# A change to a kernel

A Trainium2 kernel in Tile. Each change is traced through the code before it is run; then its result is given, and at the end why.

## The inputs

From the reference program:

~~~python
D_MODEL = 1024
BATCH = 1
SEQ = 512
DEPTH = 2
DEC_BATCH = 1
DEC_SEQ = 256
PAST_LEN = 128
N_MIXERS = 2
N_FOURIER_LAYERS = (DEPTH + 1) // 2
N_GDN_LAYERS = DEPTH // 2
FNET_GROUP_DIM = 128
FNET_GROUPS = D_MODEL // FNET_GROUP_DIM
GDN_HEAD_DIM = 128
GDN_HEADS = D_MODEL // GDN_HEAD_DIM
GDN_QK_DIM = GDN_HEADS * GDN_HEAD_DIM
GDN_V_DIM = GDN_HEADS * GDN_HEAD_DIM
GDN_QKV_DIM = 2 * GDN_QK_DIM + GDN_V_DIM
GDN_PROJ_DIM = GDN_QKV_DIM + GDN_V_DIM + 4 * GDN_HEADS
CONV_K = 5
CHUNK = 64
FFN_DIM = ((8 * D_MODEL + 3 * 256 - 1) // (3 * 256)) * 256
EPS = 1e-6
kernel_name = 'hybrid_fnet_gdn_adaln_encoder'
_drawn_inputs = setup_inputs
def setup_inputs(seed: int = 0) -> dict:
    key = jax.random.key(seed)
    ks = jax.random.split(key, 24)
    D = D_MODEL
    def nrm(k, shape, scale):
        return jax.random.normal(k, shape, jnp.float32) * scale
    dt = jnp.exp(jax.random.uniform(ks[13], (N_GDN_LAYERS, 2, GDN_HEADS), jnp.float32,
                                    minval=math.log(1e-3), maxval=math.log(1e-1)))
    return {
        'x_prompt': nrm(ks[0], (BATCH, SEQ, D), 1.0),
        'x_sample': nrm(ks[1], (DEC_BATCH, DEC_SEQ, D), 1.0),
        'c_prompt': nrm(ks[2], (BATCH, D), 1.0),
        'c_sample': nrm(ks[3], (DEC_BATCH, D), 1.0),
        'ada_w': nrm(ks[4], (DEPTH, D, 6 * D), 0.5 * D ** -0.5),
        'ada_b': nrm(ks[5], (DEPTH, 6 * D), 0.02),
        'norm_mix_g': 1.0 + nrm(ks[6], (DEPTH, D), 0.02),
        'norm_ffn_g': 1.0 + nrm(ks[7], (DEPTH, D), 0.02),
        'fnet_w': nrm(ks[8], (N_FOURIER_LAYERS, D, D), D ** -0.5),
        'fnet_b': nrm(ks[9], (N_FOURIER_LAYERS, D), 0.02),
        'gdn_w_in': nrm(ks[10], (N_GDN_LAYERS, D, GDN_PROJ_DIM), D ** -0.5),
        'gdn_conv_w': nrm(ks[11], (N_GDN_LAYERS, CONV_K, GDN_QKV_DIM), CONV_K ** -0.5),
        'gdn_a_log': jnp.log(jax.random.uniform(ks[12], (N_GDN_LAYERS, 2, GDN_HEADS), jnp.float32,
                                                minval=1.0, maxval=16.0)),
        'gdn_dt_bias': dt + jnp.log(-jnp.expm1(-dt)),
        'gdn_norm_g': 1.0 + nrm(ks[14], (N_GDN_LAYERS, GDN_HEAD_DIM), 0.02),
        'gdn_w_out': nrm(ks[15], (N_GDN_LAYERS, GDN_V_DIM, D), GDN_V_DIM ** -0.5),
        'ffn_w_gu': nrm(ks[16], (DEPTH, D, 2 * FFN_DIM), D ** -0.5),
        'ffn_w_down': nrm(ks[17], (DEPTH, FFN_DIM, D), FFN_DIM ** -0.5),
        'final_ada_w': nrm(ks[18], (D, 2 * D), 0.5 * D ** -0.5),
        'final_ada_b': nrm(ks[19], (2 * D,), 0.02),
        'final_norm_g': 1.0 + nrm(ks[20], (D,), 0.02),
    }
def setup_inputs(seed=0):
    import zlib
    import numpy as np
    out = dict(_drawn_inputs(seed))
    spreads = {}
    factors = {'norm_mix_g': 7.861,
     'norm_ffn_g': 7.021,
     'fnet_b': 8.0,
     'gdn_norm_g': 25.971,
     'final_norm_g': 9.345,
     'final_ada_b': 2.966}
    for name, (base, spread) in spreads.items():
        noise = np.random.default_rng([zlib.crc32(name.encode()), seed]).standard_normal(out[name].shape)
        drawn = base * np.exp(spread * noise) if base else spread * noise
        out[name] = __import__('jax').numpy.asarray(drawn.astype(out[name].dtype))
    for name, factor in factors.items():
        out[name] = (out[name] * factor).astype(out[name].dtype)
    return out
~~~

## The kernel

This version passes the check below. Parts that the changes do not touch are left out, as marked.

~~~python
import math
from contextlib import ExitStack
import numpy as np
import concourse.bass as bass
import concourse.tile as tile
from concourse import mybir
from concourse._compat import with_exitstack
F32 = mybir.dt.float32
F32R = mybir.dt.float32r
AF = mybir.ActivationFunctionType
ALU = mybir.AluOpType
AX = mybir.AxisListType
PSUM = bass.MemoryType.PSUM
DRAM = bass.MemoryType.DRAM
P = 128
D = 1024
KC = D // P
S0, S1 = 512, 256
T = S0 + S1
NT = T // P
SEGS = ((0, S0), (S0, S1))
FFN = 2816
HC = FFN // P
H = 8
EPS = 1e-6
PARTS = ((0, 8), (8, 7), (15, 7))
NEV0, NEV1 = S0 // 4 + 1, S1 // 4 + 1
BASE = 16
LEVELS = (16, 32, 64)
UN = (P + 1) * P
LANES = NT * P // BASE
LSTEP = BASE * (P + 1)
NEGBIG = -1e30
HOP = 1200.0
LEAD = 6000.0
_TAB = {}
def _tables():
    cols = {}
    parts = []
    def add(name, a):
        cols[name] = (sum(p.shape[1] for p in parts), a.shape[1])
        parts.append(a.astype(np.float32))
    i = np.arange(P)
    ph = 2 * np.pi * ((i[:, None] * i[None, :]) % P) / P
    add("cosd", np.cos(ph))
    add("sind", np.sin(ph))
    for g, s in ((0, S0), (1, S1)):
        sc = 1.0 / math.sqrt(s * P)
        for kt in range(s // 2 // P):
            t = kt * P + i
            for par in (0, 1):
                cs = np.arange(par, s // 2 + 1, 2)
                ss = np.arange(par if par else 2, s // 2, 2)
                a = 2 * np.pi * ((t[:, None] * cs[None, :]) % s) / s
                b = 2 * np.pi * ((t[:, None] * ss[None, :]) % s) / s
                add(f"seq{g}_{kt}_{par}", np.concatenate([np.cos(a) * sc, np.sin(b) * sc], 1))
    fcols = sum(p.shape[1] for p in parts)
    tri = np.triu(np.ones((P, P)))
    add("tri", tri)
    add("trl", tri.T)
    for b in LEVELS:
        add(f"L{b}", (((i[:, None] // (2 * b)) == (i[None, :] // (2 * b))) & ((i[:, None] // b) != (i[None, :] // b))))
    for b in LEVELS:
        even = ((i // b) % 2 == 0)[:, None]
        add(f"A{b}", np.where(even, tri, tri.T))
        add(f"B{b}", np.where(even, tri.T, tri))
    e16 = np.zeros((P, BASE * BASE))
    e16[:] = np.eye(BASE).reshape(1, -1)
    add("eye16", e16)
    tab = np.concatenate(parts, 1)
    _TAB.update(cols=cols, fcols=fcols, tab=np.ascontiguousarray(tab), n=tab.shape[1])
_tables()
COLS = _TAB["cols"]
FCOLS = _TAB["fcols"]
GCOLS = _TAB["n"] - FCOLS
DBG = {}
@with_exitstack
# ... lines 78 to 81 left out
):
    nc = tc.nc
    V, A_, G = nc.vector, nc.scalar, nc.gpsimd
    const = ctx.enter_context(tc.tile_pool(name="const", reuse_waits="tile", bufs=1))
    wpool = ctx.enter_context(tc.tile_pool(name="wpool", reuse_waits="tile", bufs=2))
    hpool = ctx.enter_context(tc.tile_pool(name="hpool", reuse_waits="tile", bufs=1))
    dram = ctx.enter_context(tc.tile_pool(name="dram", reuse_waits="tile", bufs=1, space=DRAM))
    def dbg(name, tiles):
        if name in DBG:
            for c, t in enumerate(tiles):
                nc.sync.dma_start(DBG[name][c], t)
    ident = const.tile([P, P], F32, name="ident")
    nc.sync.dma_start(ident, ident_d)
    ones = const.tile([P, P], F32, name="ones")
    V.memset(ones, 1.0)
    eps = const.tile([P, 1], F32, name="eps")
    V.memset(eps, EPS)
    lnq = const.tile([P, 1], F32, name="lnq")
    V.memset(lnq, -0.5 * math.log(P))
    def mm(out, lhsT, rhs, start=True, stop=True, **kw):
        nc.tensor.matmul(out, lhsT, rhs, start=start, stop=stop, **kw)
    def ln_exp_tables(after):
        with tc.issue_after(after.ins):
            return nc.scalar.preload_act_table_set("natural_log_exp_and_others")
    def load_block(w2d, k0, kc, m0):
        stg = wpool.tile([P, KC, P], F32, name="stg", bufs=2)
        nc.sync.dma_start(stg[:, :kc, :], w2d[k0 * P : (k0 + kc) * P, m0 : m0 + P].rearrange("(k p) n -> p k n", p=P))
        wh = wpool.tile([P, KC, P], F32R, name="wh")
        with tc.high_priority():
            A_.copy(wh[:, :kc, :], stg[:, :kc, :])
        wl = wpool.tile([P, KC, P], F32R, name="wl")
        with tc.high_priority():
            V.tensor_tensor(wl[:, :kc, :], stg[:, :kc, :], wh[:, :kc, :].bitcast(F32), ALU.subtract)
        return wh, wl
    def product(pool, w, ah, al, kc, tick=None):
        wh, wl = w
        out = []
        for g, (lo, ln) in enumerate(SEGS):
            ps = pool.tile([P, ln], F32, name=f"pr{g}", bufs=2 - g if pool.name == "ppr1" else None)
            for k in range(kc):
                for n, (a, b) in enumerate(((wh, ah), (wh, al), (wl, ah))):
                    mm(ps, a[:, k, :], b[k][:, lo : lo + ln], start=(k == 0 and n == 0), stop=(k == kc - 1 and n == 2))
                if tick:
                    tick(ln * 3 * 0.425)
            out.append(ps)
        return out
    def split_to(ah, al, src, eng=None):
        A_.copy(ah, src)
        (eng or V).tensor_tensor(al, src, ah.bitcast(F32), ALU.subtract)
    hh = [hpool.tile([P, T], F32R, name=f"hh{c}") for c in range(KC)]
    hl = [hpool.tile([P, T], F32R, name=f"hl{c}") for c in range(KC)]
    modT = const.tile([P, 14, KC, 2], F32, name="modT")
    biasT = const.tile([P, 14 * KC], F32, name="biasT")
    gT = const.tile([P, 50], F32, name="gT")
    cwT = const.tile([P, 120], F32, name="cwT")
    csT = const.tile([P, KC, 32], F32, name="csT")
    amod = const.tile([P, 5, KC, 2], F32, name="amod")
    def setup(ps_sm, wk):
        c16 = wk.tile([16, P], F32, name="c16")
# ... lines 141 to 143 left out
        rows = wk.tile([P, P], F32, name="rows")
        nc.sync.dma_start(rows[0:96, :], ada_b.rearrange("l (s p) -> (l s) p", p=P))
        nc.sync.dma_start(rows[96:112, :], final_ada_b.rearrange("(s p) -> s p", p=P))
        rows2 = wk.tile([P, P], F32, name="rows2")
# ... lines 148 to 152 left out
        rows3 = wk.tile([P, P], F32, name="rows3")
        nc.sync.dma_start(rows3[0:120, :], gdn_conv_w.rearrange("l d (s p) -> (l d s) p", p=P))
        V.memset(csT, 0.0)
        pt = ps_sm.tile([P, 512], F32, name="sm")
# ... lines 157 to 164 left out
    def ada(s, ps_sm, apool):
        w2d, c0 = (ada_w[s // 6], (s % 6) * D) if s < 12 else (final_ada_w, (s - 12) * D)
        ps = ps_sm.tile([P, 512], F32, name="sm")
        for k in range(KC):
            at = apool.tile([P, D], F32, name="at", bufs=3)
# ... lines 170 to 173 left out
        av = apool.tile([P, 256], F32, name="av", bufs=1)
        V.tensor_copy(av, ps[:, 0:256])
        pt = ps_sm.tile([P, 512], F32, name="sm")
# ... lines 177 to 184 left out
    SH, SC = (0, 3, 6, 9, 12), (1, 4, 7, 10, 13)
    GATE = (2, 5, 8, 11)
    GOFF = (0, 16, 8, 24, 32)
    def make_amod(n):
        V.scalar_tensor_tensor(amod[:, n], modT[:, SC[n]], 1.0,
                               gT[:, GOFF[n] : GOFF[n] + KC].unsqueeze(2).to_broadcast([P, KC, 2]), ALU.add, ALU.mult)
    def rms_scale(xs, psp, wk, load):
        acc = None
        for c in range(KC):
            sq = wk.tile([P, T], F32, name="sq", bufs=3)
# ... lines 195 to 199 left out
        rs = wk.tile([P, T], F32, name="rs", bufs=1)
        if load:
            ins = ln_exp_tables(ins)
        for g, (lo, ln) in enumerate(SEGS):
            ps = psp.tile([P, ln], F32, name=f"pr{g}")
# ... lines 205 to 209 left out
    def modulated(n, c, x, rs, wk):
        t = wk.tile([P, T], F32, name="nt", bufs=2)
        for g, (lo, ln) in enumerate(SEGS):
            V.scalar_tensor_tensor(t[:, lo : lo + ln], x[:, lo : lo + ln], amod[:, n, c, g : g + 1], rs[:, lo : lo + ln],
                                   ALU.mult, ALU.mult)
        return t
    def norm_h(n, xs, psp, wk, load=True):
        make_amod(n)
        rs = rms_scale(xs, psp, wk, load)
        for c in range(KC):
            t = modulated(n, c, xs[c], rs, wk)
            for g, (lo, ln) in enumerate(SEGS):
                sh = modT[:, SH[n], c, g : g + 1]
                A_.activation(hh[c][:, lo : lo + ln], t[:, lo : lo + ln], AF.Identity, bias=sh)
                V.scalar_tensor_tensor(hl[c][:, lo : lo + ln], t[:, lo : lo + ln], sh, hh[c][:, lo : lo + ln].bitcast(F32),
                                       ALU.add, ALU.subtract)
    def residual(x, ps, gate, m):
        for g, (lo, ln) in enumerate(SEGS):
            V.scalar_tensor_tensor(x[:, lo : lo + ln], ps[g], modT[:, gate, m, g : g + 1], x[:, lo : lo + ln],
                                   ALU.mult, ALU.add)
    def ffn(l, xs, psp, wk, between):
        wgu, wdn = ffn_w_gu[l], ffn_w_down[l]
        for c0, cn in PARTS:
            gh, gl = [], []
            for i in range(cn):
                m = c0 + i
                pg = product(psp, load_block(wgu, 0, KC, m * P), hh, hl, KC)
                sg = wk.tile([P, T], F32, name="sg", bufs=2)
# ... lines 238 to 242 left out
                ah = wk.tile([P, T], F32R, name=f"gh{i}", bufs=1)
                al = wk.tile([P, T], F32R, name=f"gl{i}", bufs=1)
# ... lines 245 to 252 left out
    xd = dram.tile([KC, P, T], F32, name="xd")
    with ExitStack() as l0:
        xpool = l0.enter_context(tc.tile_pool(name="xpool0", reuse_waits="tile", bufs=1))
        xs = [xpool.tile([P, T], F32, name=f"x{c}") for c in range(KC)]
        apool = l0.enter_context(tc.tile_pool(name="apool", reuse_waits="tile", bufs=1))
        psm = l0.enter_context(tc.tile_pool(name="psm0", reuse_waits="tile", bufs=2, space=PSUM))
        with ExitStack() as fs:
            pbig = fs.enter_context(tc.tile_pool(name="pbig0", reuse_waits="tile", bufs=3, space=PSUM))
            fp = fs.enter_context(tc.tile_pool(name="fp", reuse_waits="tile", bufs=1))
            wk = fs.enter_context(tc.tile_pool(name="fwk", reuse_waits="tile", bufs=2))
            xt = fp.tile([P, NT, D], F32, name="xt")
# ... lines 264 to 266 left out
            ftab = fp.tile([P, FCOLS], F32, name="ftab")
            nc.sync.dma_start(ftab, tab_d[:, :FCOLS])
            setup(psm, wk)
            ss = fp.tile([P, NT], F32, name="ss")
            for j in range(NT):
                junk = wk.tile([P, D], F32, name="junk", bufs=1)
# ... lines 273 to 276 left out
            xe = [fp.tile([P, D], F32, name=f"xe{i}") for i in range(3)]
            xo = [fp.tile([P, D], F32, name=f"xo{i}") for i in range(3)]
            for i, (a, b) in enumerate(pairs):
                xb = wk.tile([P, D], F32, name="junk", bufs=1)
# ... lines 281 to 287 left out
            for c in range(KC):
                pt = pbig.tile([P, 1024], F32, name="big")
# ... lines 290 to 292 left out
                ps = pbig.tile([P, 1024], F32, name="big")
# ... lines 294 to 301 left out
                pc = wk.tile([P, NC0 + NC1], F32, name="pc")
                sn = wk.tile([P, S0 // 2 + S1 // 2 - 2], F32, name="sn")
# ... lines 304 to 315 left out
                pf = pbig.tile([P, 1024], F32, name="big")
# ... lines 317 to 320 left out
                ts_ = wk.tile([P, NC0 + NC1 - 4], F32, name="ts_")
                A_.copy(ts_, pf[:, 512 : 512 + NC0 + NC1 - 4])
                mx = wk.tile([P, T], F32, name="mx")
# ... lines 324 to 329 left out
        with ExitStack() as fs:
            fp = fs.enter_context(tc.tile_pool(name="fp2", reuse_waits="tile", bufs=1))
            ppr = fs.enter_context(tc.tile_pool(name="ppr0", reuse_waits="tile", bufs=2, space=PSUM))
            ada(2, psm, apool)
            gb = fp.tile([P, KC, 2], F32, name="gb")
# ... lines 335 to 343 left out
        with ExitStack() as fs:
            wk = fs.enter_context(tc.tile_pool(name="wk0", reuse_waits="tile", bufs=1))
            ppr = fs.enter_context(tc.tile_pool(name="ppr0b", reuse_waits="tile", bufs=2, space=PSUM))
# ... lines 347 to 349 left out
            def between():
                cnt[0] += 1
                if todo and cnt[0] % 4 == 1:
                    ada(todo.pop(0), psm, apool)
# ... lines 354 to 360 left out
    ogd = dram.tile([H, P, T], F32, name="ogd")
    xe = dram.tile([KC, P, T], F32, name="xe")
    gcd = dram.tile([NT * 16, P], F32, name="gcd")
    with ExitStack() as gs:
        ga = gs.enter_context(tc.tile_pool(name="ga", reuse_waits="tile", bufs=1))
        gp = gs.enter_context(tc.tile_pool(name="gp", reuse_waits="tile", bufs=1))
        dgp = gs.enter_context(tc.tile_pool(name="dgp", reuse_waits="tile", bufs=2, space=DRAM))
        psm = gs.enter_context(tc.tile_pool(name="psm1", reuse_waits="tile", bufs=3, space=PSUM))
        pax = gs.enter_context(tc.tile_pool(name="pax1", reuse_waits="tile", bufs=2, space=PSUM))
        ppr = gs.enter_context(tc.tile_pool(name="ppr1", reuse_waits="tile", bufs=1, space=PSUM))
        win = gdn_w_in[0]
        gtab = gp.tile([P, GCOLS], F32, name="gtab")
        nc.sync.dma_start(gtab, tab_d[:, FCOLS:])
        def mask(name, n=1):
            o, w = COLS[name]
            o -= FCOLS
            m = gtab[:, o : o + w]
            return m if n == 1 else m.unsqueeze(1).to_broadcast([P, n, w])
        def work(name="wa", bufs=2):
            return ga.tile([P, T + 2], F32, name=name, bufs=bufs)
        al = gp.tile([P, 16], F32, name="al")
        nc.sync.dma_start(al, gdn_a_log[0].rearrange("a h -> (a h)").partition_broadcast(P))
        dtb = gp.tile([P, 16], F32, name="dtb")
# ... lines 384 to 388 left out
        for g, (lo, ln) in enumerate(SEGS):
            A_.copy(abT[:, lo : lo + ln], pab[g])
        abk = gp.tile([P, NT, 32], F32, name="uu")
        for j in range(NT):
            pt = psm.tile([P, 512], F32, name="sm")
# ... lines 394 to 396 left out
        lg = gp.tile([P, NT, 32], F32, name="rl")
        A_.activation(lg, abk, AF.Abs)
        A_.activation(lg, lg, AF.Exp, scale=-1.0)
        A_.activation(lg, lg, AF.Ln, bias=1.0)
        gg = gp.tile([P, NT, 16], F32, name="tmp")
        V.scalar_tensor_tensor(gg, abk[:, :, 0:16], 0.0, lg[:, :, 0:16], ALU.max, ALU.add)
        V.scalar_tensor_tensor(gg, gg, -1.0, al.unsqueeze(1).to_broadcast([P, NT, 16]), ALU.mult, ALU.mult)
        ngml = gp.tile([P, NT, 16], F32, name="ngml")
        V.scalar_tensor_tensor(ngml, abk[:, :, 16:32], 0.0, lg[:, :, 16:32], ALU.min, ALU.subtract)
        gc = gp.tile([P, NT, 16], F32, name="gc")
        pt = psm.tile([P, 512], F32, name="sm")
# ... lines 408 to 411 left out
        V.tensor_copy(gc[:, :, 8:16], pt[:, 48:96].rearrange("p (t h) -> p t h", h=8))
        V.tensor_tensor(ngml, ngml, gc, ALU.subtract)
        tot = gp.tile([P, NT, 16], F32, name="tot")
        V.tensor_copy(tot, pt[:, 96:192].rearrange("p (t h) -> p t h", h=16))
        kds = gp.tile([P, NT, 16], F32, name="kds")
        V.tensor_tensor(kds, tot, ngml, ALU.add)
        A_.activation(kds, kds, AF.Exp)
        A_.activation(tot, tot, AF.Exp)
        neg = gp.tile([P, NT, 16], F32, name="neg")
        A_.activation(neg, gc, AF.Exp)
        V.tensor_scalar(neg, neg, -1.0, None, ALU.mult)
        pt = psm.tile([P, 512], F32, name="sm")
        nc.tensor.transpose(pt[:96, :P], gc.rearrange("p t h -> p (t h)"), ident)
        gcr = gp.tile([96, P], F32, name="xx", bufs=4)
        V.tensor_copy(gcr, pt[:96, :P])
        nc.sync.dma_start(gcd, gcr)
        gcd_v = gcd.rearrange("(t d h) i -> h d t i", d=2, h=8)
        def dram_full(t):
            return bass.AP(t.tensor, t.offset, [[P, P], [UN, NT], [1, P]])
        def dram_lanes(t):
            return bass.AP(t.tensor, t.offset, [[LSTEP, LANES], [P, BASE], [1, BASE]])
        solved = [dgp.tile([NT * UN], F32, name=f"solved{i}", bufs=1) for i in range(2)]
        zero = work()
        V.memset(zero[:, :T], 0.0)
        for i in range(2):
            nc.sync.dma_start(dram_full(solved[i]), zero[:, :T].rearrange("p (t i) -> p t i", i=P))
        o16 = COLS["eye16"][0] - FCOLS
        eye16 = gtab[:LANES, o16 : o16 + BASE * BASE]
        def silu_factor(e, src, eng):
            eng.tensor_scalar(e, src, -44.0, None, ALU.max)
            A_.activation(e, e, AF.Exp, scale=-1.0)
            A_.activation(e, e, AF.Ln, bias=1.0)
            A_.activation(e, e, AF.Exp, scale=-1.0)
        other = {"gen": None, "credit": 0.0, "need": 0.0}
        def tick(ns):
            other["credit"] += ns
            while other["gen"] is not None and other["credit"] >= other["need"]:
                other["credit"] -= other["need"]
                advance()
        def advance():
            try:
                other["need"] = next(other["gen"])
            except StopIteration:
                other["gen"] = None
        def start(gen):
            drain()
            other.update(gen=gen, credit=0.0, need=0.0)
        def drain():
            while other["gen"] is not None:
                advance()
        pad = ga.tile([P, T + 6], F32, name="pad")
# ... lines 463 to 465 left out
        def conv_block(h, which, pool, tag, bufs):
            wb = load_block(win, 0, KC, which * D + h * P)
            pq = product(ppr, wb, hh, hl, KC, tick)
            with tc.high_priority():
                A_.copy(pad[:, 2 : 2 + S0], pq[0])
                A_.copy(pad[:, S0 + 4 : T + 4], pq[1])
            acc = work()
            for d in range(5):
                wc = cwT[:, d * 24 + which * 8 + h : d * 24 + which * 8 + h + 1]
                if d == 0:
                    V.tensor_scalar(acc, pad[:, d : d + T + 2], wc, None, ALU.mult)
                else:
                    V.scalar_tensor_tensor(acc, pad[:, d : d + T + 2], wc, acc, ALU.mult, ALU.add)
            e = work("we")
            silu_factor(e, acc, G)
            out = pool.tile([P, T], F32, name=tag, bufs=bufs)
            V.tensor_tensor(out[:, :S0], acc[:, :S0], e[:, :S0], ALU.mult)
            V.tensor_tensor(out[:, S0:], acc[:, S0 + 2 :], e[:, S0 + 2 :], ALU.mult)
            return out
        def feat_norm(src, scale, bias, pool, sq, rs):
            A_.activation(sq, src, AF.Square)
            for lo, ln in SEGS:
                ps = pool.tile([P, 512], F32, name="ax" if pool is pax else "sm")
                mm(ps[:, :ln], ones, sq[:, lo : lo + ln])
                if pool is pax:
                    tick(ln * 1.67)
                A_.activation(rs[:, lo : lo + ln], ps[:, :ln], AF.Ln, bias=eps, scale=scale)
            A_.activation(rs, rs, AF.Exp, scale=-0.5, bias=bias)
            return rs
        def tiles6(ap):
            return ap.rearrange("p (t i) -> p t i", i=P)
        NB = 3
        def pairwise(lhs, rhs, done, transpose=False):
            for b0 in range(0, NT, NB):
                pt = pax.tile([P, 512], F32, name="ax")
                for i in range(NB):
                    sl = slice((b0 + i) * P, (b0 + i + 1) * P)
                    o = pt[:, i * P : (i + 1) * P]
                    if transpose:
                        nc.tensor.transpose(o, lhs[:, sl], ident)
                    else:
                        mm(o, lhs[:, sl], rhs[:, sl])
                done(b0, tiles6(pt[:, : NB * P]))
                tick(NB * 215.0)
        def token_major(src, name):
            out = gp.tile([P, NT, P], F32, name=name, bufs=2)
            pairwise(src, None, lambda b0, ps: A_.copy(out[:, b0 : b0 + NB], ps), transpose=True)
            return out
        def both(ap, n=NT):
            return ap.unsqueeze(1).to_broadcast([P, 2, n, P])
        def prepare(h):
            def col(t, d, j):
                return t[:, j, d * 8 + h : d * 8 + h + 1]
            pm = gp.tile([P, 2, NT, P], F32, name="pm", bufs=2)
            for d in range(2):
                nc.sync.dma_start(pm[:, d], gcd_v[h, d].partition_broadcast(P))
            kT = conv_block(h, 1, gp, "kT", 2)
            qd = gp.tile([P, 2, NT, P], F32, name="qd", bufs=2)
            A_.activation(qd, pm, AF.Exp)
            for d in range(2):
                G.affine_select(pm[:, d], pm[:, d], pattern=[[0, NT], [1 - 2 * d, P]], compare_op=ALU.is_ge, fill=NEGBIG,
                                base=0, channel_multiplier=2 * d - 1)
                for j in range(NT):
                    A_.activation(pm[:, d, j], pm[:, d, j], AF.Exp, bias=col(ngml, d, j))
            at = gp.tile([P, NT, P], F32, name="at", bufs=2)
            V.tensor_tensor(at, pm[:, 0], pm[:, 1], ALU.add)
            qT = conv_block(h, 0, ga, "qT", 1)
            rs = feat_norm(kT, 1.0, 0.0, pax, work()[:, :T], work("we")[:, :T])
            V.tensor_tensor(kT, kT, rs, ALU.mult)
            vT = conv_block(h, 2, ga, "vT", 1)
            pairwise(kT, kT, lambda b0, ps: V.tensor_tensor(at[:, b0 : b0 + NB], ps, at[:, b0 : b0 + NB], ALU.mult))
            atd = dgp.tile([NT * UN], F32, name="atd")
            nc.sync.dma_start(dram_full(atd), at)
            cc = solve(h, atd)
            rs = feat_norm(qT, 1.0, lnq, pax, work()[:, :T], work("we")[:, :T])
            V.tensor_tensor(qT, qT, rs, ALU.mult)
            V.tensor_tensor(qd, qd, both(tiles6(qT)), ALU.mult)
            kk = token_major(kT, "kk")
            wb = load_block(win, 0, KC, 3 * D + h * P)
            pz = product(ppr, wb, hh, hl, KC, tick)
            e = work("we")[:, :T]
            zs = gp.tile([P, T], F32, name="zs", bufs=2)
            with tc.high_priority():
                for g, (lo, ln) in enumerate(SEGS):
                    A_.copy(zs[:, lo : lo + ln], pz[g])
            silu_factor(e, zs, G)
            V.tensor_tensor(zs, e, zs, ALU.mult)
            vk = token_major(vT, "vk")
            pairwise(kT, qT, lambda b0, ps: V.tensor_tensor(pm[:, :, b0 : b0 + NB], both(ps, NB), pm[:, :, b0 : b0 + NB], ALU.mult))
            return pm, qd, at, cc, kT, kk, vk, zs
        def solve(h, atd):
            uu = gp.tile([LANES, 2, BASE * BASE], F32, name="uu")
            nc.sync.dma_start(uu[:, 0].rearrange("p (a b) -> p a b", b=BASE), dram_lanes(atd))
            V.tensor_copy(uu[:, 1], uu[:, 0][:, ::-1])
            u4 = uu.rearrange("p d (a b) -> p d a b", b=BASE)
            rl = gp.tile([LANES, 2, BASE * BASE], F32, name="rl")
            V.tensor_copy(rl, eye16.unsqueeze(1).to_broadcast([LANES, 2, BASE * BASE]))
            r4 = rl.rearrange("p d (a b) -> p d a b", b=BASE)
            tmp = gp.tile([LANES, BASE * BASE // 2], F32, name="tmp")
            for k in range(BASE - 1):
                n = BASE - 1 - k
                sh = [LANES, 2, k + 1, n]
                t = tmp[:, : 2 * (k + 1) * n].rearrange("p (d a b) -> p d a b", d=2, a=k + 1)
                V.tensor_tensor(t, r4[:, :, : k + 1, k : k + 1].to_broadcast(sh), u4[:, :, k : k + 1, k + 1 :].to_broadcast(sh), ALU.mult)
                V.tensor_tensor(r4[:, :, : k + 1, k + 1 :], r4[:, :, : k + 1, k + 1 :], t, ALU.subtract)
            V.tensor_tensor(uu[:, 0], rl[:, 0], rl[:, 1][:, ::-1], ALU.add)
            V.tensor_tensor(uu[:, 0], uu[:, 0], eye16, ALU.subtract)
            nc.sync.dma_start(dram_lanes(solved[h % 2]), uu[:, 0].rearrange("p (a b) -> p a b", b=BASE))
            cc = gp.tile([P, NT, P], F32, name="cc", bufs=2)
            nc.sync.dma_start(cc, dram_full(solved[h % 2]))
            return cc
        def invert(h, at, cc):
            rr = gp.tile([P, 2, NT, P], F32, name="rr")
            halves = range(0, NT, NB)
            yield LEAD
            for lv in LEVELS:
                r1, r2, ps = {}, {}, {}
                for b0 in halves:
                    cm = cc[:, b0 : b0 + NB]
                    r1[b0] = gp.tile([P, NB, P], F32, name="r1", bufs=2)
                    r2[b0] = gp.tile([P, NB, P], F32, name="r2", bufs=2)
                    V.tensor_tensor(r1[b0], cm, mask(f"A{lv}", NB), ALU.mult)
                    G.tensor_tensor(r2[b0], cm, mask(f"B{lv}", NB), ALU.mult)
                yield HOP
                t1 = {}
                for b0 in halves:
                    pt = psm.tile([P, 512], F32, name="sm")
                    for i in range(NB):
                        nc.tensor.transpose(pt[:, i * P : (i + 1) * P], r1[b0][:, i], ident)
                    t1[b0] = gp.tile([P, NB, P], F32, name="t1", bufs=2)
                    A_.copy(t1[b0], tiles6(pt[:, : NB * P]))
                yield HOP
                zz = {}
                for b0 in halves:
                    pt = psm.tile([P, 512], F32, name="sm")
                    for i in range(NB):
                        mm(pt[:, i * P : (i + 1) * P], at[:, b0 + i], t1[b0][:, i])
                    zz[b0] = gp.tile([P, NB, P], F32, name="r1", bufs=2)
                    V.tensor_tensor(zz[b0], tiles6(pt[:, : NB * P]), mask(f"L{lv}", NB), ALU.mult)
                yield HOP
                for b0 in halves:
                    cm = cc[:, b0 : b0 + NB]
                    pt = psm.tile([P, 512], F32, name="sm")
                    for i in range(NB):
                        mm(pt[:, i * P : (i + 1) * P], zz[b0][:, i], r2[b0][:, i])
                    V.tensor_tensor(cm, cm, tiles6(pt[:, : NB * P]), ALU.subtract)
            for b0 in halves:
                for d in range(2):
                    G.affine_select(rr[:, d, b0 : b0 + NB], cc[:, b0 : b0 + NB], pattern=[[0, NB], [1 - 2 * d, P]],
                                    compare_op=ALU.is_ge, fill=0.0, base=0, channel_multiplier=2 * d - 1)
            return rr
        def scan(h, pm, qd, at, cc, kT, kk, vk, zs):
            def col(t, d, j):
                return t[:, j, d * 8 + h : d * 8 + h + 1]
            rr = yield from invert(h, at, cc)
            st = gp.tile([P, 2, NT, P], F32, name="st")
            yy = gp.tile([P, 2, NT, P], F32, name="yy")
            orders = ((0, (0, 1, 2, 3)), (1, (3, 2, 1, 0)), (0, (4, 5)), (1, (5, 4)))
            for stp in range(4):
                live = [(d, od, od[stp]) for d, od in orders if stp < len(od)]
                xx, yk = {}, {}
                if stp:
                    yield HOP
                for d, od, j in live:
                    if stp == 0:
                        xx[d, j] = vk[:, j]
                    else:
                        pk = psm.tile([P, 512], F32, name="sm")
                        mm(pk[:, :P], kT[:, j * P : (j + 1) * P], st[:, d, j])
                        xx[d, j] = gp.tile([P, P], F32, name="xx", bufs=4)
                        V.scalar_tensor_tensor(xx[d, j], pk[:, :P], col(neg, d, j), vk[:, j], ALU.mult, ALU.add)
                yield HOP
                for d, od, j in live:
                    py = psm.tile([P, 512], F32, name="sm")
                    mm(py[:, :P], rr[:, d, j], xx[d, j])
                    if stp + 1 < len(od):
                        yk[d, j] = gp.tile([P, P], F32, name="yk", bufs=4)
                        A_.activation(yk[d, j], py[:, :P], AF.Copy, scale=col(kds, d, j))
                    A_.copy(yy[:, d, j], py[:, :P])
                if yk:
                    yield HOP
                for d, od, j in live:
                    if stp + 1 == len(od):
                        continue
                    jn = od[stp + 1]
                    pu = psm.tile([P, 512], F32, name="sm")
                    mm(pu[:, :P], kk[:, j], yk[d, j])
                    if stp == 0:
                        A_.copy(st[:, d, jn], pu[:, :P])
                    else:
                        V.scalar_tensor_tensor(st[:, d, jn], st[:, d, j], col(tot, d, j), pu[:, :P], ALU.mult, ALU.add)
            yield HOP
            firsts = {(d, od[0]) for d, od in orders}
            ob = gp.tile([P, T], F32, name="ob")
            for b0 in range(0, NT, NB):
                po = psm.tile([P, 512], F32, name="sm")
                for j in range(b0, b0 + NB):
                    ops = []
                    for d in range(2):
                        if (d, j) not in firsts:
                            ops.append((st[:, d, j], qd[:, d, j]))
                        ops.append((yy[:, d, j], pm[:, d, j]))
                    for i, (a, b) in enumerate(ops):
                        mm(po[:, (j - b0) * P : (j - b0 + 1) * P], a, b, start=(i == 0), stop=(i == len(ops) - 1))
                A_.copy(ob[:, b0 * P : (b0 + NB) * P], po[:, : NB * P])
            flat = "p t i -> p (t i)"
            sq = gp.tile([P, NT, P], F32, name="sqo").rearrange(flat)
            yield 2 * HOP
            rs = feat_norm(ob, 1.0 / P, 0.0, psm, sq, gp.tile([P, 2, NT, P], F32, name="rr")[:, 0].rearrange(flat))
            V.scalar_tensor_tensor(ob, ob, gT[:, 48:49], rs, ALU.mult, ALU.mult)
            V.tensor_tensor(zs, ob, zs, ALU.mult)
            nc.sync.dma_start(ogd[h], zs)
        with tc.manual_schedule(engines={mybir.EngineType.PE}):
            ready = prepare(0)
            for h in range(1, H):
                start(scan(h - 1, *ready))
                ready = prepare(h)
            start(scan(H - 1, *ready))
            for h in range(H - 1):
                ob = work()[:, :T]
                nc.sync.dma_start(ob, ogd[h])
                split_to(hh[h], hl[h], ob)
            for m in range(KC):
                po = product(ppr, load_block(gdn_w_out[0], 0, H - 1, m * P), hh, hl, H - 1, tick)
                xm = work("we")[:, :T]
                nc.sync.dma_start(xm, xd[m])
                residual(xm, po, GATE[2], m)
                nc.sync.dma_start(xe[m], xm)
            drain()
    with ExitStack() as l1:
        xpool = l1.enter_context(tc.tile_pool(name="xpool1", reuse_waits="tile", bufs=1))
        xs = [xpool.tile([P, T], F32, name=f"x{c}") for c in range(KC)]
        ppr = l1.enter_context(tc.tile_pool(name="ppr2", reuse_waits="tile", bufs=2, space=PSUM))
        pbig = l1.enter_context(tc.tile_pool(name="pbig2", reuse_waits="tile", bufs=2, space=PSUM))
        for c in range(KC):
            nc.sync.dma_start(xs[c], xe[c])
        wk = l1.enter_context(tc.tile_pool(name="wk1", reuse_waits="tile", bufs=1))
        ob = wk.tile([P, T], F32, name="ol")
# ... lines 704 to 709 left out
        norm_h(3, xs, ppr, wk, False)
        ffn(1, xs, ppr, wk, lambda: None)
        dbg("x4", xs)
        make_amod(4)
        rs = rms_scale(xs, ppr, wk, True)
        for c in range(KC):
            t = modulated(4, c, xs[c], rs, wk)
            for g, (lo, ln) in enumerate(SEGS):
                A_.activation(t[:, lo : lo + ln], t[:, lo : lo + ln], AF.Identity, bias=modT[:, SH[4], c, g : g + 1])
            pt = pbig.tile([P, 1024], F32, name="big")
            for j in range(NT):
                nc.tensor.transpose(pt[:, j * P : (j + 1) * P], t[:, j * P : (j + 1) * P], ident)
            yt = wk.tile([P, NT, P], F32, name="yt", bufs=2)
# ... lines 723 to 726 left out
_INS = ['x_prompt', 'x_sample', 'c_prompt', 'c_sample', 'ada_w', 'ada_b', 'norm_mix_g', 'norm_ffn_g', 'fnet_w', 'fnet_b',
        'gdn_w_in', 'gdn_conv_w', 'gdn_a_log', 'gdn_dt_bias', 'gdn_norm_g', 'gdn_w_out', 'ffn_w_gu', 'ffn_w_down',
        'final_ada_w', 'final_ada_b', 'final_norm_g']
_OUTS = [((1, S0, D), 'float32'), ((1, S1, D), 'float32')]
def kernel(**inputs):
# ... lines 732 to 737 left out
    for name, a in host:
        arrays[f"in_{name}_dram"] = a
        args.append(nc.dram_tensor(f"in_{name}_dram", a.shape, mybir.dt.from_np(a.dtype), kind="ExternalInput").ap())
    for i, (shape, dtype) in enumerate(_OUTS):
        args.append(nc.dram_tensor(f"out_{i}_dram", shape, mybir.dt.from_np(np.dtype(dtype)), kind="ExternalOutput").ap())
# ... lines 743 to 747 left out
~~~

## The check

Each version is built for the chip and then run in the instruction-level simulator with its race detector on. The run must end, and the outputs must be finite and agree with the reference within bounds. A version can fail by a data race, a semaphore race, a deadlock, NaN or inf, wrong values, a read of memory that it has not written, or a refusal by the build. The simulator fills memory that was never written with NaN and refuses most reads of bytes that still belong to an earlier tile. Tile gives a tile its slot at its first write; tiles of one tag take their slots in the order in which the code first writes them, while other ready work may be reordered; a deadlock over slots is found when the kernel is built.

## Change 1, to the kernel above

~~~diff
--- before.py
+++ after.py
@@ -1,3 +1,4 @@
+import heapq
 import math
 from contextlib import ExitStack
 import numpy as np
@@ -31,8 +32,9 @@
 LANES = NT * P // BASE
 LSTEP = BASE * (P + 1)
 NEGBIG = -1e30
-HOP = 1200.0
-LEAD = 6000.0
+HOP = 1150.0
+PLACES = (16500.0, 19000.0, 24500.0, 27500.0, 33000.0)
+SCAN = 35000.0
 _TAB = {}
 def _tables():
     cols = {}
@@ -59,7 +61,8 @@
     add("tri", tri)
     add("trl", tri.T)
     for b in LEVELS:
-        add(f"L{b}", (((i[:, None] // (2 * b)) == (i[None, :] // (2 * b))) & ((i[:, None] // b) != (i[None, :] // b))))
+        add(f"L{b}", 1.0 * (((i[:, None] // (2 * b)) == (i[None, :] // (2 * b))) & ((i[:, None] // b) != (i[None, :] // b)))
+            * (-1.0 if b == LEVELS[-1] else 1.0))
     for b in LEVELS:
         even = ((i // b) % 2 == 0)[:, None]
         add(f"A{b}", np.where(even, tri, tri.T))
@@ -122,7 +125,7 @@
                 for n, (a, b) in enumerate(((wh, ah), (wh, al), (wl, ah))):
                     mm(ps, a[:, k, :], b[k][:, lo : lo + ln], start=(k == 0 and n == 0), stop=(k == kc - 1 and n == 2))
                 if tick:
-                    tick(ln * 3 * 0.425)
+                    tick(ln * 3 * 0.421)
             out.append(ps)
         return out
     def split_to(ah, al, src, eng=None):
@@ -442,23 +445,28 @@
             A_.activation(e, e, AF.Exp, scale=-1.0)
             A_.activation(e, e, AF.Ln, bias=1.0)
             A_.activation(e, e, AF.Exp, scale=-1.0)
-        other = {"gen": None, "credit": 0.0, "need": 0.0}
+        line = {"now": 0.0, "n": 0, "due": []}
+        def at_time(t, fn):
+            line["n"] += 1
+            heapq.heappush(line["due"], (t, line["n"], fn))
+        def run_next():
+            t, _, fn = heapq.heappop(line["due"])
+            fn()
         def tick(ns):
-            other["credit"] += ns
-            while other["gen"] is not None and other["credit"] >= other["need"]:
-                other["credit"] -= other["need"]
-                advance()
-        def advance():
-            try:
-                other["need"] = next(other["gen"])
-            except StopIteration:
-                other["gen"] = None
-        def start(gen):
-            drain()
-            other.update(gen=gen, credit=0.0, need=0.0)
+            line["now"] += ns
+            while line["due"] and line["due"][0][0] <= line["now"]:
+                run_next()
         def drain():
-            while other["gen"] is not None:
-                advance()
+            while line["due"]:
+                line["now"] = max(line["now"], line["due"][0][0])
+                run_next()
+        def run(gen):
+            def step():
+                with tc.high_priority():
+                    wait = next(gen, None)
+                if wait is not None:
+                    at_time(line["now"] + wait, step)
+            return step
         pad = ga.tile([P, T + 6], F32, name="pad")
         V.memset(pad[:, 0:2], 0.0)
         V.memset(pad[:, S0 + 2 : S0 + 4], 0.0)
@@ -487,8 +495,6 @@
             for lo, ln in SEGS:
                 ps = pool.tile([P, 512], F32, name="ax" if pool is pax else "sm")
                 mm(ps[:, :ln], ones, sq[:, lo : lo + ln])
-                if pool is pax:
-                    tick(ln * 1.67)
                 A_.activation(rs[:, lo : lo + ln], ps[:, :ln], AF.Ln, bias=eps, scale=scale)
             A_.activation(rs, rs, AF.Exp, scale=-0.5, bias=bias)
             return rs
@@ -506,7 +512,6 @@
                     else:
                         mm(o, lhs[:, sl], rhs[:, sl])
                 done(b0, tiles6(pt[:, : NB * P]))
-                tick(NB * 215.0)
         def token_major(src, name):
             out = gp.tile([P, NT, P], F32, name=name, bufs=2)
             pairwise(src, None, lambda b0, ps: A_.copy(out[:, b0 : b0 + NB], ps), transpose=True)
@@ -519,6 +524,7 @@
             pm = gp.tile([P, 2, NT, P], F32, name="pm", bufs=2)
             for d in range(2):
                 nc.sync.dma_start(pm[:, d], gcd_v[h, d].partition_broadcast(P))
+            base = line["now"]
             kT = conv_block(h, 1, gp, "kT", 2)
             qd = gp.tile([P, 2, NT, P], F32, name="qd", bufs=2)
             A_.activation(qd, pm, AF.Exp)
@@ -529,18 +535,29 @@
                     A_.activation(pm[:, d, j], pm[:, d, j], AF.Exp, bias=col(ngml, d, j))
             at = gp.tile([P, NT, P], F32, name="at", bufs=2)
             V.tensor_tensor(at, pm[:, 0], pm[:, 1], ALU.add)
+            out = {"pm": pm, "qd": qd, "at": at, "kT": kT}
+            def norm_k():
+                rs = feat_norm(kT, 1.0, 0.0, pax, work()[:, :T], work("we")[:, :T])
+                V.tensor_tensor(kT, kT, rs, ALU.mult)
+            def chunk_kk():
+                pairwise(kT, kT, lambda b0, ps: V.tensor_tensor(at[:, b0 : b0 + NB], ps, at[:, b0 : b0 + NB], ALU.mult))
+                atd = dgp.tile([NT * UN], F32, name="atd")
+                nc.sync.dma_start(dram_full(atd), at)
+                out["cc"] = solve(h, atd)
+                out["kk"] = token_major(kT, "kk")
+            def norm_q():
+                rs = feat_norm(qT, 1.0, lnq, pax, work()[:, :T], work("we")[:, :T])
+                V.tensor_tensor(qT, qT, rs, ALU.mult)
+                V.tensor_tensor(qd, qd, both(tiles6(qT)), ALU.mult)
+            def chunk_kq():
+                pairwise(kT, qT, lambda b0, ps: V.tensor_tensor(pm[:, :, b0 : b0 + NB], both(ps, NB), pm[:, :, b0 : b0 + NB], ALU.mult))
+            def values():
+                out["vk"] = token_major(vT, "vk")
+            for t, fn in zip(PLACES, (norm_k, chunk_kk, norm_q, chunk_kq, values)):
+                at_time(base + t, fn)
+            at_time(base + SCAN, run(scan(h, out)))
             qT = conv_block(h, 0, ga, "qT", 1)
-            rs = feat_norm(kT, 1.0, 0.0, pax, work()[:, :T], work("we")[:, :T])
-            V.tensor_tensor(kT, kT, rs, ALU.mult)
             vT = conv_block(h, 2, ga, "vT", 1)
-            pairwise(kT, kT, lambda b0, ps: V.tensor_tensor(at[:, b0 : b0 + NB], ps, at[:, b0 : b0 + NB], ALU.mult))
-            atd = dgp.tile([NT * UN], F32, name="atd")
-            nc.sync.dma_start(dram_full(atd), at)
-            cc = solve(h, atd)
-            rs = feat_norm(qT, 1.0, lnq, pax, work()[:, :T], work("we")[:, :T])
-            V.tensor_tensor(qT, qT, rs, ALU.mult)
-            V.tensor_tensor(qd, qd, both(tiles6(qT)), ALU.mult)
-            kk = token_major(kT, "kk")
             wb = load_block(win, 0, KC, 3 * D + h * P)
             pz = product(ppr, wb, hh, hl, KC, tick)
             e = work("we")[:, :T]
@@ -550,10 +567,9 @@
                     A_.copy(zs[:, lo : lo + ln], pz[g])
             silu_factor(e, zs, G)
             V.tensor_tensor(zs, e, zs, ALU.mult)
-            vk = token_major(vT, "vk")
-            pairwise(kT, qT, lambda b0, ps: V.tensor_tensor(pm[:, :, b0 : b0 + NB], both(ps, NB), pm[:, :, b0 : b0 + NB], ALU.mult))
-            return pm, qd, at, cc, kT, kk, vk, zs
+            out["zs"] = zs
         def solve(h, atd):
+            se = G
             uu = gp.tile([LANES, 2, BASE * BASE], F32, name="uu")
             nc.sync.dma_start(uu[:, 0].rearrange("p (a b) -> p a b", b=BASE), dram_lanes(atd))
             V.tensor_copy(uu[:, 1], uu[:, 0][:, ::-1])
@@ -566,8 +582,8 @@
                 n = BASE - 1 - k
                 sh = [LANES, 2, k + 1, n]
                 t = tmp[:, : 2 * (k + 1) * n].rearrange("p (d a b) -> p d a b", d=2, a=k + 1)
-                V.tensor_tensor(t, r4[:, :, : k + 1, k : k + 1].to_broadcast(sh), u4[:, :, k : k + 1, k + 1 :].to_broadcast(sh), ALU.mult)
-                V.tensor_tensor(r4[:, :, : k + 1, k + 1 :], r4[:, :, : k + 1, k + 1 :], t, ALU.subtract)
+                se.tensor_tensor(t, r4[:, :, : k + 1, k : k + 1].to_broadcast(sh), u4[:, :, k : k + 1, k + 1 :].to_broadcast(sh), ALU.mult)
+                se.tensor_tensor(r4[:, :, : k + 1, k + 1 :], r4[:, :, : k + 1, k + 1 :], t, ALU.subtract)
             V.tensor_tensor(uu[:, 0], rl[:, 0], rl[:, 1][:, ::-1], ALU.add)
             V.tensor_tensor(uu[:, 0], uu[:, 0], eye16, ALU.subtract)
             nc.sync.dma_start(dram_lanes(solved[h % 2]), uu[:, 0].rearrange("p (a b) -> p a b", b=BASE))
@@ -577,7 +593,6 @@
         def invert(h, at, cc):
             rr = gp.tile([P, 2, NT, P], F32, name="rr")
             halves = range(0, NT, NB)
-            yield LEAD
             for lv in LEVELS:
                 r1, r2, ps = {}, {}, {}
                 for b0 in halves:
@@ -586,7 +601,12 @@
                     r2[b0] = gp.tile([P, NB, P], F32, name="r2", bufs=2)
                     V.tensor_tensor(r1[b0], cm, mask(f"A{lv}", NB), ALU.mult)
                     G.tensor_tensor(r2[b0], cm, mask(f"B{lv}", NB), ALU.mult)
-                yield HOP
+                if lv != LEVELS[0]:
+                    yield HOP
+                if lv == LEVELS[-1]:
+                    for d in range(2):
+                        G.affine_select(rr[:, d], cc, pattern=[[0, NT], [1 - 2 * d, P]], compare_op=ALU.is_ge, fill=0.0,
+                                        base=0, channel_multiplier=2 * d - 1)
                 t1 = {}
                 for b0 in halves:
                     pt = psm.tile([P, 512], F32, name="sm")
@@ -608,16 +628,19 @@
                     pt = psm.tile([P, 512], F32, name="sm")
                     for i in range(NB):
                         mm(pt[:, i * P : (i + 1) * P], zz[b0][:, i], r2[b0][:, i])
-                    V.tensor_tensor(cm, cm, tiles6(pt[:, : NB * P]), ALU.subtract)
-            for b0 in halves:
-                for d in range(2):
-                    G.affine_select(rr[:, d, b0 : b0 + NB], cc[:, b0 : b0 + NB], pattern=[[0, NB], [1 - 2 * d, P]],
-                                    compare_op=ALU.is_ge, fill=0.0, base=0, channel_multiplier=2 * d - 1)
+                    if lv != LEVELS[-1]:
+                        V.tensor_tensor(cm, cm, tiles6(pt[:, : NB * P]), ALU.subtract)
+                    else:
+                        hp = P // 2
+                        A_.copy(rr[:hp, 0, b0 : b0 + NB, hp:], tiles6(pt[:hp, : NB * P])[:, :, hp:])
+                        A_.copy(rr[hp:, 1, b0 : b0 + NB, :hp], tiles6(pt[hp:, : NB * P])[:, :, :hp])
             return rr
-        def scan(h, pm, qd, at, cc, kT, kk, vk, zs):
+        def scan(h, src):
+            pm, qd, kT, kk = src["pm"], src["qd"], src["kT"], src["kk"]
             def col(t, d, j):
                 return t[:, j, d * 8 + h : d * 8 + h + 1]
-            rr = yield from invert(h, at, cc)
+            rr = yield from invert(h, src["at"], src["cc"])
+            vk, zs = src["vk"], src["zs"]
             st = gp.tile([P, 2, NT, P], F32, name="st")
             yy = gp.tile([P, 2, NT, P], F32, name="yy")
             orders = ((0, (0, 1, 2, 3)), (1, (3, 2, 1, 0)), (0, (4, 5)), (1, (5, 4)))
@@ -676,11 +699,8 @@
             V.tensor_tensor(zs, ob, zs, ALU.mult)
             nc.sync.dma_start(ogd[h], zs)
         with tc.manual_schedule(engines={mybir.EngineType.PE}):
-            ready = prepare(0)
-            for h in range(1, H):
-                start(scan(h - 1, *ready))
-                ready = prepare(h)
-            start(scan(H - 1, *ready))
+            for h in range(H):
+                prepare(h)
             for h in range(H - 1):
                 ob = work()[:, :T]
                 nc.sync.dma_start(ob, ogd[h])
~~~

### Trace

**Step 1. The diff by hunk.**
- `heapq` is imported. `HOP` becomes 1150, `LEAD` goes, and `PLACES` and `SCAN` are new.
- Table `L64` is negated, with its shape unchanged.
- `product` ticks `ln * 3 * 0.421`.
- The credit scheduler becomes a heap `line`, and `run` steps a generator.
- The ticks in `feat_norm` and `pairwise` are removed.
- `prepare` defers five closures and the scan. They touch tags `wa`, `we`, `ax`, `kk`, `vk`, `cc`, `atd`, `uu`, `rl`, `tmp`, and buffers `kT`, `qT`, `vT`, `at`, `pm`, `qd`.
- `solve` moves two operations per trip to GpSimd.
- `invert` drops two yields, moves the `affine_select` calls, and writes two quadrants of `rr` from PSUM at level 64.
- `scan` takes a dict.
- The driver loop loses `start`, and with it the calls to `drain()`.

**Step 2. Level 64 arithmetic.** Does writing only quadrants of `rr` lose terms? Before level 64, `cc` holds the 64-wide diagonal blocks, and its off-diagonal quadrants are zero from `zero`. The old code gave `cc - pt`. The new table negates `zz`, so `pt` is already the negative, and it is nonzero only off the diagonal. `affine_select` with d=0 keeps `i - p >= 0`, the upper triangle, and `rr[:hp, 0, ..., hp:]` is its upper right quadrant. With d=1 the lower left matches. The boolean table becomes float through `1.0 *`. The values agree.

**Step 3. Engine legality.** `affine_select` reads `cc` and writes `rr`, both SBUF. The `se = G` operations read and write `rl`, `uu` and `tmp`, all SBUF fp32. The new PSUM reads are `A_.copy` on ScalarE, starting at partition 0 or 64, which is legal. The Trainium skill's GPSIMD page warns that consecutive Pool instructions are no barrier between cores; here each lane stays on its own partition, and the framework places the semaphores.

**Step 4. PSUM banks.** `ax` has 2, `sm` 3, `pr0` 2 and `pr1` 1, which makes 8. Deferred matmuls now fall between two k of an open group. They use other tiles and so other banks, and a `start` there does not clear the open group's bits: the Trainium skill's PSUM page limits the clear to one bank and the written quadrants.

**Step 5. Trace clock.** Let u = 256·3·0.421 = 323.328. A product with kc = 8 ticks eight times by 2u, then eight times by u: 24u. Four products make `prepare` 96u, or 31039 ns. Nothing else advances `now` inside it.

**Step 6. The five closures.** Are their names bound when they run?
- `norm_k` at 16500 is 51.03u, run at 52u. `qT` was traced at 48u, and the product for `vT` is open.
- `chunk_kk` at 19000 is 58.8u, run at 60u.
- `norm_q` at 24500 is 75.8u, run at 76u, in the z product.
- `chunk_kq` at 27500 is 85.05u, run at 86u.
- `values` at 33000 is 102.06u, run at 104u, inside the next head. `vT` is bound, and its single buffer is next written after 96 + 72 = 168u.

All reads follow their writers, and `out["zs"]` is set at 96u.

**Step 7. The scan's yields.** `invert` yields 2 at level 16 (the first is skipped by `if lv != LEVELS[0]`), then 3 and 3: 8. The scan steps yield 2 at `stp` 0 (no leading yield), 3, 3, and 2 at `stp` 3, where `yk` is empty: 10. One `yield HOP` precedes `ob`, which makes 19. Then `yield 2 * HOP` stands before `feat_norm` and `nc.sync.dma_start(ogd[h], zs)`.

**Step 8. The scan's clock for an inner head, base at 0.** `SCAN` is 108.25u. The next head's first product ticks at 98, 100, ..., 112, then 113 to 120, so the scan starts at 110u. `HOP` is 3.557u.
- First trips: due 113.56, run at 114; due 117.56, run at 118; due 121.56, run at 122.
- Middle: steps 4 to 12 run at 126, 130, 134, 138, 142, 146, 150, 154, 158. Steps 13 and 14 run at 162 and 166.
- Last: due 169.56, run at 170; then 174, 178, 182. Step 19 is due at 185.56, and ticks of u stand at 185 to 192, so it runs at 186.
- After it, `2 * HOP` is 7.11u, so the final piece is due at 193.11u.

**Step 9. Slots across heads.** `pm` of head h is last read at 186u, before head h+2's `pm` at 192u. `zs` of head h is read at about 194u and reused at 288u. `rr` is free before the next scan at 206u. Ordinary heads overlap without a cyclic slot wait.

**Step 10. The end of the driver.** What happens to head 6? With its base at 0, `prepare(7)` covers 96u to 192u. The final piece of scan 6 is due at 193.11u, so it is still in the heap when `prepare(7)` returns. The next traced code is `for h in range(H - 1):` with `nc.sync.dma_start(ob, ogd[h])`, h = 0 to 6. That loop calls neither `tick` nor `drain()`.

The old driver called `start(scan(H - 1, ...))`, whose first line `drain()` guaranteed that scan 6 was finished before this loop. That call is gone. The only remaining `drain()` stands after the output products.

So `ogd[6]` is read in trace order before `nc.sync.dma_start(ogd[6], zs)` is traced. The write appears at 194u, at the first tick of the first `gdn_w_out` product. Dependencies come from trace order, so the pair becomes a read followed by a write, and the read is not held for the data. No earlier line writes `ogd[6]`: each head writes only its own slice.

**Step 11. Margin of that count.** The gap is 1.11u, or 360 ns of trace clock. It does not depend on hardware timing, since `now` is Python arithmetic. Heads 0 to 5 finish by head 7's first tick, so only slice 6 is affected. Its bytes go through `split_to(hh[6], hl[6], ob)` into every output product.

**Step 12. Head 7.** Its scan is due at 204.25u, within eight products of 21u from 192u. The final `drain()` precedes the later block, so it closes.

**Step 13. Forecast.** The certain fault is the read of `ogd[6]` before its only writer, on every schedule. It should be met first as a read of never-written DRAM. If the simulator let that pass, NaN would follow in `hh[6]` and in `xe`. Nothing earlier was found to stop the build or the run.

Verdict before the run: it reads memory that it has not written, or goes out of bounds (chance of passing: 4 in 100).

### Result

The version produced NaN or inf.

~~~text
NonfiniteError: ogd_5953 has 98304 nan elements, 100%
~~~

## Trying a fix

Step 10 found this fault. The 98304 elements of `ogd_5953` are 128·768, one head's slice of `ogd`, wholly NaN: `ogd[6]`, read before scan 6 traces its write. A repair can finish heads 0 to 6 there, leaving head 7's scan to overlap the output products.

~~~diff
--- before.py
+++ after.py
@@ -569,4 +569,5 @@
             V.tensor_tensor(zs, e, zs, ALU.mult)
             out["zs"] = zs
+            return out
         def solve(h, atd):
             se = G
@@ -699,7 +700,9 @@
             V.tensor_tensor(zs, ob, zs, ALU.mult)
             nc.sync.dma_start(ogd[h], zs)
+            src["done"] = True
         with tc.manual_schedule(engines={mybir.EngineType.PE}):
-            for h in range(H):
-                prepare(h)
+            heads = [prepare(h) for h in range(H)]
+            while any("done" not in src for src in heads[:-1]):
+                run_next()
             for h in range(H - 1):
                 ob = work()[:, :T]
~~~

The loop pops the one piece due at 193.11u, so `ogd[6]` is written in trace order before its read; head 7's `values` at 198.06u and scan at 204.25u stay queued for the output products. No tile or slot is added. The remaining risk is a fault hidden behind the NaN: head 7's deferred scan beside the `gdn_w_out` products, or the level 64 values, which step 2 found equal. Chance of passing: 87 in 100.

The patched version passed the check.

The run confirms that tracing scan 6 before the read loop suffices; the patched version was not run on a chip. The patch cures the order and keeps head 7's overlap with the output products. It moves only scan 6's last piece, from the first tick of the first output product to before the read loop. Head 7's scan need not stay queued for the order: a `drain()` before the loop would also order the store, at the cost of head 7's overlap.

## Why change 1 failed

For its data, a read here waits only for writes traced before it; this rule comes from the framework's access history, and the trace order from the Python code. In the passing kernel, `start(scan(H - 1, *ready))` guaranteed that order for the read of `ogd[6]`, because `start` begins with `drain()`, though the ticks in `prepare(7)` had already finished scan 6. A chip would meet the same fault (not run): the program itself loads the slice before storing it, so `hh[6]` and `hl[6]` would get whatever DRAM held.

The trace in hindsight. The forecast had the right fault, but its verdict named an unwritten or out-of-bounds read, and the run was classed as NaN or inf. Steps 7, 8 and 10 decide it and hold; they rest on no left-out line. Heads 0 to 5 do finish by head 7's first tick, since head 5's last piece is due at 97.11u and runs at 98u. Step 13 expected the unwritten read to be met first as such and placed the NaN, as a fallback, in `hh[6]` and `xe`; the message reports NaN on `ogd` itself. The patched version keeps the negated `L64`, the quadrant copies and the Pool work in `solve`, and its pass agrees with steps 2 to 4 in the simulator.

To carry over. When a change replaces explicit drains with callbacks due at trace times, compute the due time of the last store of each buffer and compare it with the point where its reader is traced, above all for the last heads at the end of the driver loop.
